# A change to a kernel

A Trainium2 kernel in raw Bass. Each change is traced through the code before it is run; then its result is given, and at the end why.

## The inputs

From the reference program:

~~~python
D_MODEL = 1024
BATCH = 1
SEQ = 256
DEPTH = 2
CTX_LEN = 256
GRID_W = 64
ROPE_BASE = 10000.0
EPS = 1e-6
DA_HEADS = 4
DA_DIM = 64
DA_VDIM = 2 * DA_DIM
Q_BLOCK = 128
SW_HEADS = 8
SW_KV_HEADS = 2
SW_GROUP = SW_HEADS // SW_KV_HEADS
SW_DIM = 64
WINDOW = 128
RT_HEADS = 4
RT_KDIM = 64
RT_VDIM = 128
RT_CHUNK = 128
BRANCH_W = 512
N_BRANCH = 3
SPLIT_SIZES = (
    DA_HEADS * 2 * DA_DIM, DA_HEADS * 2 * DA_DIM, DA_HEADS * DA_VDIM,
    SW_HEADS * SW_DIM, SW_KV_HEADS * SW_DIM, SW_KV_HEADS * SW_DIM,
    RT_HEADS * RT_KDIM, RT_HEADS * RT_KDIM, RT_HEADS * RT_VDIM,
    RT_HEADS * RT_VDIM,
    N_BRANCH * D_MODEL,
)
D_IN = sum(SPLIT_SIZES)
N_EXPERTS = 16
N_GROUPS = 4
EXPERTS_PER_GROUP = N_EXPERTS // N_GROUPS
TOP_K = 2
D_EXPERT = 512
kernel_name = "hybrid_diffusion_trunk_diffattn_swa_retnet_groupmoe"
_drawn_inputs = setup_inputs
def setup_inputs(seed: int = 0) -> dict:
    key = jax.random.key(seed)
    ks = jax.random.split(key, 24)
    nrm = lambda k, shape, s: jax.random.normal(k, shape, jnp.float32) * s
    L, D, E, F = DEPTH, D_MODEL, N_EXPERTS, D_EXPERT
    gamma_logit = jnp.log(2.0 ** (5.0 + jnp.arange(RT_HEADS, dtype=jnp.float32)) - 1.0)
    return {
        "x": nrm(ks[0], (BATCH, SEQ, D), 1.0),
        "c": nrm(ks[1], (BATCH, D), 1.0),
        "ctx": nrm(ks[2], (BATCH, CTX_LEN, D), 1.0),
        "c_ctx": nrm(ks[3], (D,), 1.0),
        "w_ada": nrm(ks[4], (L, D, 6 * D), 0.5 * D ** -0.5),
        "b_ada": nrm(ks[5], (L, 6 * D), 0.01),
        "norm_mix_g": 1.0 + nrm(ks[6], (L, D), 0.05),
        "norm_ffn_g": 1.0 + nrm(ks[7], (L, D), 0.05),
        "w_in": nrm(ks[8], (L, D, D_IN), D ** -0.5),
        "diff_lambda": nrm(ks[9], (L, 4, DA_DIM), 0.1),
        "diff_subln_g": 1.0 + nrm(ks[10], (L, DA_VDIM), 0.05),
        "swa_sink": nrm(ks[11], (L, SW_HEADS), 0.5),
        "ret_decay": gamma_logit + nrm(ks[12], (L, 2, RT_HEADS), 0.1),
        "ret_gn_g": 1.0 + nrm(ks[13], (L, RT_HEADS * RT_VDIM), 0.05),
        "w_branch": nrm(ks[14], (L, N_BRANCH, BRANCH_W, D), BRANCH_W ** -0.5),
        "w_out": nrm(ks[15], (L, D, D), D ** -0.5),
        "router_w": nrm(ks[16], (D, E), D ** -0.5),
        "router_b": nrm(ks[17], (E,), 0.01),
        "w_exp_gate": nrm(ks[18], (L, E, D, F), D ** -0.5),
        "w_exp_up": nrm(ks[19], (L, E, D, F), D ** -0.5),
        "w_exp_down": nrm(ks[20], (L, E, F, D), F ** -0.5),
        "final_g": 1.0 + nrm(ks[21], (D,), 0.05),
    }
def setup_inputs(seed=0):
    import zlib
    import numpy as np
    out = dict(_drawn_inputs(seed))
    spreads = {}
    factors = {'swa_sink': 8.0}
    for name, (base, spread) in spreads.items():
        noise = np.random.default_rng([zlib.crc32(name.encode()), seed]).standard_normal(out[name].shape)
        drawn = base * np.exp(spread * noise) if base else spread * noise
        out[name] = jnp.asarray(drawn.astype(out[name].dtype))
    for name, factor in factors.items():
        out[name] = (out[name] * factor).astype(out[name].dtype)
    return out
~~~

## The kernel

This version passes the check below. Parts that the changes do not touch are left out, as marked.

~~~python
import math
from contextlib import ExitStack
import numpy as np
import concourse.bass as bass
from concourse import mybir
ALU = mybir.AluOpType
ACT = mybir.ActivationFunctionType
AX = mybir.AxisListType
F32 = mybir.dt.float32
BF16 = mybir.dt.bfloat16
I32 = mybir.dt.int32
P = 128
D = 1024
KD = D // P
SEQ = 256
CTX = 256
TOK = CTX + SEQ
NT = TOK // P
XT = CTX // P
DEPTH = 2
GRID_W = 64
EPS = 1e-6
HD = 64
SCALE = HD ** -0.5
DA_H, SW_H, SW_KV, RT_H = 4, 8, 2, 4
WINDOW = P
BW = 512
KB = BW // P
EXPERTS = 16
GROUPS = 4
FE = 512
KF = FE // P
COLS = 256
RING = 6
TILE = KD * COLS
CAPS = ((P,) * 4 + (96,) * 6 + (64,) * 6, (64,) * EXPERTS)
# ... lines 37 to 40 left out
MODS = 6 * KD
# ... lines 42 to 48 stand in the diff
DIRECT = 8
C_ID, C_COS, C_SIN, C_TRI, C_ONE, C_TOK, C_MUP, C_MLO, C_E, C_PRI, C_TIE, C_NUM, C_END = (int(v) for v in np.cumsum(
    [0, P, SEQ, SEQ, P, P, 2 * NT, P, P, EXPERTS, EXPERTS, EXPERTS, P]))
TAB = 384
def shape_constants():
# ... lines 54 to 56 left out
    rows, cols = (t // GRID_W).astype(np.float32), (t % GRID_W).astype(np.float32)
# ... lines 58 to 90 left out
    pieces, at, col = [], 0, 0
# ... lines 92 to 94 left out
        at, col = at + w, col + FE * w // P
    return pieces
def stores(cap):
    return sum(n for _, _, n, _ in token_pieces(cap))
def weight_tiles():
    order, slots, expert_slots = [], [], []
    last, fills = [None] * RING, [0] * RING
    at = 0
    def add(key):
        nonlocal at
        s = at % RING
        fills[s] += 1
        order.append(key)
        slots.append((s, fills[s], last[s]))
        last[s] = key
        at += 1
# ... lines 111 to 135 left out
        at = 2 * first
# ... lines 137 to 140 left out
        self.engine, self.sem, self.n = engine, sem, 0
# ... lines 142 to 145 left out
class Moe:
    def __init__(self, sem, name):
# ... lines 148 to 156 left out
        self.hidT_kept = sem(name + "_hidden_kept")
# ... lines 158 to 164 stand in the diff
        self.idx = sem(name + "_tokens_in")
        self.rows = sem(name + "_rows_in")
        self.weights = sem(name + "_weights_in")
        self.rowsT = sem(name + "_rows_turned")
        self.kept = sem(name + "_rows_kept")
# ... lines 170 to 176 left out
        self.y = sem(name + "_y_out")
def trunk(nc, x, c, ctx, c_ctx, w_ada, b_ada, norm_mix_g, norm_ffn_g, w_in, diff_lambda, diff_subln_g,
# ... lines 179 to 195 left out
    with ExitStack() as stack:
        def sb(name, cols, dt=F32):
            return stack.enter_context(nc.sbuf_tensor(name, [P, cols], dt))
        def sem(name):
            return stack.enter_context(nc.semaphore(name))
        res = sb("residual", NT * D)[:, :].rearrange("p (t d) -> p t d", t=NT)
        hT = sb("hT", KD * TOK)[:, :].rearrange("p (k t) -> p k t", k=KD)
# ... lines 203 to 205 left out
        mods = sb("mods", DEPTH * 2 * 2 * KD)[:, :].rearrange("p (l c m) -> p l c m", l=DEPTH, c=2)
# ... lines 207 to 218 left out
        rstd = sb("rstd", NT)
# ... lines 220 to 236 left out
        top, wsel, dest = small("top", 1), small("wsel", 2), small("dest", 2)
# ... lines 238 to 248 left out
        def region(at, n):
            assert at + n <= ARENA
            return arena[:, at:at + n]
        def chunks(at, k, n=TOK):
            return region(at, k * n).rearrange("p (k t) -> p k t", k=k)
        cqT, ckT, cv, cg = chunks(2048, 2), chunks(3072, 2), chunks(4096, NT, BW), chunks(0, NT, BW)
# ... lines 255 to 259 left out
        bk_raw = region(20992, TOK)
        rope_tmp = chunks(23040, 2, SEQ)
        fin_tmp = [region(14848, BW), None, region(23552, BW)]
# ... lines 263 to 269 stand in the diff
        lam_in = region(0, DEPTH * 4 * HD)
        lam_t = region(512, DEPTH * 2 * HD)
        rows_in = chunks(1024, 2, P)
# ... lines 273 to 280 left out
        f_tok = chunks(19968, NT - XT, D)
        ffn_row = chunks(6144, 4, D)
        h_tok = chunks(10240, NT, D)
# ... lines 284 to 290 stand in the diff
        ident = cst[:, C_ID:C_ID + P]
# ... lines 292 to 299 left out
        PC_SUB, PC_GN = 0, DEPTH
        ps = stack.enter_context(nc.psum_tensor("ps", [P, 8, 512], F32))
# ... lines 302 to 304 left out
        expert_in = [[sem(f"expert_{name}{way}_in") for name in ("gate", "up", "down")] for way in range(2)]
        ada_ready = sem("ada_ready")
        ident_in, cond_in, bias_in = sem("ident_in"), sem("cond_in"), [sem(f"bias{n}_in") for n in range(4)]
# ... lines 308 to 311 left out
        lam_exp, gam_ready = sem("lam_exp"), sem("gam_ready")
# ... lines 313 to 321 stand in the diff
        max_ready, divided = sem("max_ready"), sem("probs_divided")
# ... lines 323 to 328 left out
        g1_in, ffn_in, g2_in, fg_in = sem("g1_rows_in"), sem("ffn_rows_in"), sem("g2_rows_in"), sem("fg_row_in")
# ... lines 330 to 339 left out
        picked = [sem(f"results_of_tile{i}_in") for i in range(NT)]
        x_done, f_ready, out_done = sem("x_done"), sem("final_ready"), sem("out_done")
        y_scaled = sem("y_scaled")
        moe = Moe(sem, "moe")
        more = [More(sem, f"more{l}") for l in range(DEPTH)]
# ... lines 345 to 351 stand in the diff
        def projections(l):
# ... lines 353 to 355 left out
            def turned(col, dst, n, toks, keeper):
                for i in range(n):
                    c = col + P * i
                    out.append((c // COLS, "T", c % COLS, P, dst[:, i, :], toks, keeper))
            def rows(col, dst, width, first, keeper):
                for c in range(col, col + width, COLS):
# ... lines 362 to 370 stand in the diff
            rows(BV, bv, P, 0, "dve")
# ... lines 372 to 375 left out
        jobs = [projections(l) for l in range(DEPTH)]
# ... lines 377 to 379 left out
        n_jobs = [len(js) for js in jobs]
# ... lines 381 to 395 left out
        def released(eng, l, i):
            c = units[l][i][0] == "c"
            eng.wait_ge(c_masked if c else exps_ready, of_kind(l, i, "c" if c else "ab"))
# ... lines 399 to 405 stand in the diff
            stream, at = [], 0.0
            def add(cost, *entry):
                nonlocal at
                stream.append((entry, at))
                at += cost
            def job(i):
                wt, form, _, width, _, tok, _ = jobs[l][i]
# ... lines 413 to 432 stand in the diff
                    for g in range(1, ADA_GROUPS):
# ... lines 434 to 471 left out
            after[nc + nb + na + 1] += [("roots", 0)] + [("norm", 0, t) for t in range(first_tile(l), NT)]
# ... lines 473 to 480 left out
            for entry, t in stream:
                while steps and steps[0][0] <= t:
                    plan.append(steps.pop(0)[1])
                plan.append(entry)
            return plan + [entry for _, entry in steps]
# ... lines 486 to 494 stand in the diff
        def slot(n):
# ... lines 496 to 503 left out
        def arrived(eng, n):
            return eng.wait_ge(slot_in[slots[n][0]], 16 * slots[n][1])
        def multiplied(key):
            kind, l, j = key
# ... lines 508 to 514 stand in the diff
            if kind == "out":
                return wo_ready, 2 * before(nq, l + 1)
            return (moe.gate, moe.up, moe.down)[j], EXPERTS * l + EXPERTS - 1
# ... lines 518 to 524 stand in the diff
            k = KF if j == 2 else KD
# ... lines 526 to 539 left out
        def _(sp):
# ... lines 541 to 577 left out
            for l in range(DEPTH):
                t0 = first_tile(l)
                conds = (0, 1) if t0 == 0 else (1,)
# ... lines 581 to 587 stand in the diff
                for cnd in conds:
                    mod_row(l, cnd, 2, g_row[:, cnd, :], g1_in)
                for cnd in conds:
# ... lines 591 to 673 left out
        def _(pe):
# ... lines 675 to 691 left out
            def mods_turn(l):
                pe.wait_ge(mods_row, ADA_GROUPS * l + 1)
                for q in range(4):
                    last = pe.transpose(ps[:, 7, P * q:P * (q + 1)], mod_rows(l, 0)[:, 0, P * q:P * (q + 1)], ident)
                last.then_inc(mods_turned, 1)
            pe.wait_ge(ident_in, 16)
            pe.wait_ge(cond_in, 32)
            pe.transpose(ps[:, 0, 0:2 * KD], rows_in[0:2 * KD, 0, :], ident[0:2 * KD, 0:2 * KD]).then_inc(cols_turned, 1)
            pe.wait_ge(cond_ready, 1)
            for j in range(DIRECT):
                ada_tile(0, j)
# ... lines 703 to 723 stand in the diff
                    n = banked[l].index(("job", i))
# ... lines 725 to 737 stand in the diff
                def scores(i):
# ... lines 739 to 741 left out
                    if i == 0 or units[l][i - 1][0] != kind:
                        of = made_before(l, kind)
                        pe.wait_ge(proj_act, before(n_act, l) + sum(j[6] != "dve" for j in of))
                        pe.wait_ge(proj_dve, before(n_dve, l) + sum(j[6] == "dve" for j in of))
# ... lines 746 to 827 left out
# ... lines 828 to 834 stand in the diff
                        pe.wait_ge(fin_done, 2 * l + 2)
                        bank = 2 + j
# ... lines 837 to 854 left out
                def branch(v, k):
                    b_n, m = divmod(v - GB * l, KD)
                    n = place[("branch", l, 4 * BRANCH_ORDER[b_n] + m // 2)]
                    if k == 0:
                        if m % 2 == 0:
                            arrived(pe, n)
                        if m == 0 and b_n == 1:
                            pe.wait_ge(o_kept, base + sum(u[0] != "a" for u in units[l]))
# ... lines 863 to 870 left out
# ... lines 871 to 877 stand in the diff
                        unit(*at)
                    elif what == "turn_o":
                        turn_o(*at)
# ... lines 881 to 1040 left out
        def _(act):
# ... lines 1042 to 1053 left out
            for cnd, at in ((1, 0), (0, KD)):
                ins = act.activation(cond[:, :, 1 - cnd], ps[:, 0, at:at + KD], ACT.Silu)
            ins.then_inc(cond_ready, 1)
            sq = 0
            def squares(ready, junk_at, of, to=NT):
                nonlocal sq
                for t in range(of, to):
                    ready(t)
                    if sq:
                        act.wait_ge(sq_ready, sq)
                    act.activation(junk_at, res[:, t, :], ACT.Square, accum_out=ss[:, t:t + 1]).then_inc(sq_ready, 1)
                    sq += 1
                act.wait_ge(sq_ready, sq)
                act.activation(rstd[:, of:to], ss[:, of:to], ACT.Sqrt, bias=eps[:, :], scale=1.0 / D)\
                   .then_inc(std_ready, 1)
# ... lines 1069 to 1074 stand in the diff
                    if l > 0:
# ... lines 1076 to 1093 stand in the diff
                        act.wait_ge(gam_ready, 1)
                    for f in range(2):
                        if h >= 1:
                            act.wait_ge(ret_done, RT_H * l + h)
# ... lines 1098 to 1101 left out
                rope = before(n_rope, l)
                def job(i):
                    nonlocal rope
# ... lines 1105 to 1111 stand in the diff
                        return
                    n = tok.stop - tok.start
                    if rope >= 2:
                        act.wait_ge(rope_done, rope - 1)
                    for half in range(0, P, 2 * HD // 4):
                        other = half + 32 if half % HD == 0 else half - 32
                        act.activation(rope_tmp[half:half + 32, rope % 2, :], bank[other:other + 32, n - SEQ:n], ACT.Copy)
                    act.activation(dst[:, tok], bank[:, 0:n], ACT.Copy).then_inc(proj_act, 1)
                    rope += 1
# ... lines 1121 to 1136 left out
                def keep_turned(i):
# ... lines 1138 to 1143 left out
                    act.activation(probT[:, 0:n], ps[:, 4, 0:n], ACT.Copy).then_inc(pt_act, 1)
# ... lines 1145 to 1147 left out
                def branch_roots(b):
                    act.wait_ge(fin_sq, 2 * l + (1 if b == 2 else 2))
                    a, r = (ssc, rsc) if b == 2 else (ssh, rsh)
                    act.activation(r[:, t0:NT, :], a[:, t0:NT, :], ACT.Sqrt, bias=eps[:, :], scale=1.0 / P)\
# ... lines 1152 to 1158 stand in the diff
                    if b == 2:
                        ins = act.activation(dst, src, ACT.Copy, scale=p_col[:, PC_GN + KB * l + j:PC_GN + KB * l + j + 1])
                    else:
                        ins = act.activation(dst, src, ACT.Copy, scale=p_col[:, PC_SUB + l:PC_SUB + l + 1])
                    ins.then_inc(oT_ready, 1)
                def gate(v):
# ... lines 1165 to 1167 left out
                    act.activation(sig[:, v % 2, P * t0:TOK], ps[:, 0, P * t0:TOK], ACT.Tanh, scale=0.5).then_inc(sig_ready, 1)
# ... lines 1169 to 1174 stand in the diff
                        exps(*at)
                    elif what == "cols":
                        act.wait_ge(cols_turned, 2)
                        act.activation(p_col[:, :], ps[:, 6, 0:NCOL], ACT.Copy).then_inc(cols_kept, 1)
# ... lines 1179 to 1183 left out
                    elif what == "store_mods":
                        store_mods(act, *at)
                        for cap in sorted(set(CAPS[l]) - {P}):
                            slots_of = [s for s in range(EXPERTS) if CAPS[l][s] == cap]
                            rows = y_v[slots_of[0]:slots_of[-1] + 1, cap:P, :].rearrange("e q d -> q e d")
# ... lines 1189 to 1221 left out
                def rows_of_expert(i):
                    act.wait_ge(moe.rowsT, EXPERTS * l + i + 1)
                    keep_rows(cap_of(l, i)).then_inc(moe.rowsT_act, 1)
# ... lines 1225 to 1233 stand in the diff
                    for p, (at, wid, n, _) in enumerate(token_pieces(cap)):
# ... lines 1235 to 1241 stand in the diff
                for i in range(EXPERTS):
                    k, cols = EXPERTS * l + i, FE * cap_of(l, i) // P
# ... lines 1244 to 1246 left out
                    act.activation(silu_e[:, 0:cols], ps[:, 0, 0:cols], ACT.Silu).then_inc(moe.silu, 1)
# ... lines 1248 to 1252 left out
                largest = act.value_load(count_i[0:1, 0:1], min_val=0, max_val=TOK)
# ... lines 1254 to 1260 stand in the diff
                            act.wait_ge(m.rowsT, k)
                            keep_rows(MORE).then_inc(m.kept, 1)
                            act.wait_ge(m.up, k)
                            act.activation(silu_e[:, 0:256], ps[:, 0, 0:256], ACT.Silu).then_inc(m.silu, 1)
# ... lines 1265 to 1276 stand in the diff
        def _(dve):
# ... lines 1278 to 1315 left out
            def modulation(l, g):
# ... lines 1317 to 1322 left out
                ins = dve.tensor_tensor(row, ps[:, 7, :], row, ALU.add)
                if g != 1:
                    step(ins)
                    part = slice(P // 2, P) if g == 0 else slice(0, P // 2)
                    ins = dve.scalar_tensor_tensor(out=row[part, :], in0=row[part, :], scalar=1.0, in1=gain[part, l, :],
                                                   op0=ALU.add, op1=ALU.mult)
                ins.then_inc(mods_row, 1)
            def keep_mods(l):
# ... lines 1331 to 1356 stand in the diff
                        step(dve.tensor_tensor(ret_t[:, f, :], ret_t[:, f, :], ret_c[:, 2 + f, :], ALU.mult))
                    dve.tensor_tensor(ret_tab[:, h, :, :].rearrange("p j u -> p (j u)"), ret_t[:, 0, :], ret_t[:, 1, :],
                                      ALU.add).then_inc(ret_done, 1)
                def roped(dst, is_bk, n):
# ... lines 1361 to 1364 left out
                    if is_bk:
                        dve.wait_ge(rope_done, n + 1)
                        for kv in range(SW_KV):
                            for half in range(2):
                                ins = dve.tensor_copy(bkT[HD * half:HD * (half + 1), kv, :],
                                                      dst[HD * kv:HD * (kv + 1), :])
                                step(ins) if (kv, half) != (1, 1) else ins.then_inc(bk_done, 1)
                rope = before(n_rope, l)
                def job(i):
                    nonlocal rope
                    wt, form, at, width, dst, tok, keep = jobs[l][i]
                    if keep == "dve":
# ... lines 1377 to 1383 stand in the diff
                        rope += 1
                base = before(n_units, l)
                def maxima(i):
# ... lines 1387 to 1392 left out
                    if kind == "c":
                        if i >= 2:
                            dve.wait_ge(o_ready, g - 1)
                        for j in range(2):
                            for half in range(nk // 256):
                                near, at, cols = (t < XT) == (half == 0), P * (t % XT), slice(256 * half, 256 * (half + 1))
# ... lines 1399 to 1508 left out
                for what, *at in plans[l]:
                    if what == "job" and at[1] == KD - 1:
# ... lines 1511 to 1516 stand in the diff
                        mixers_constants()
                    elif what == "table":
# ... lines 1519 to 1535 left out
                for t in range(t0, NT):
                    cnd = int(t >= XT)
                    for half in range(2):
                        v = 2 * before(nq, l) + 2 * (t - t0) + half
                        cols = slice(512 * half, 512 * (half + 1))
# ... lines 1541 to 1543 left out
                        step(dve.tensor_tensor(mix_tmp[:, cols], ps[:, 4 + half, :], g_row[:, cnd, cols], ALU.mult))
                        dve.tensor_tensor(res[:, t, cols], res[:, t, cols], mix_tmp[:, cols], ALU.add)\
# ... lines 1546 to 1552 stand in the diff
                    step(dve.scalar_tensor_tensor(out=h_tok[:, t, :], in0=res[:, t, :], scalar=rstd[:, t:t + 1],
                                                  in1=ffn_row[:, cnd, :], op0=ALU.mult, op1=ALU.mult))
# ... lines 1555 to 1635 left out
                def rows_of_expert(i):
                    dve.wait_ge(moe.rowsT, EXPERTS * l + i + 1)
                    keep_rows(cap_of(l, i)).then_inc(moe.rowsT_dve, 1)
                def hidden_of_expert(i):
                    dve.wait_ge(moe.hidT, EXPERTS * l + i + 1)
                    keep_hidden(cap_of(l, i)).then_inc(moe.hidT_kept, 1)
                def results_of_expert(i):
                    k, cap = EXPERTS * l + i, cap_of(l, i)
# ... lines 1644 to 1652 stand in the diff
                    if i > 0:
# ... lines 1654 to 1656 left out
                    dve.tensor_tensor(hid_e[:, 0:cols], silu_e[:, 0:cols], ps[:, 1, 0:cols], ALU.mult).then_inc(moe.hid, 1)
# ... lines 1658 to 1664 left out
# ... lines 1665 to 1671 stand in the diff
                            dve.wait_ge(m.rowsT, k)
                            keep_rows(MORE).then_inc(m.kept, 1)
# ... lines 1674 to 1676 left out
# ... lines 1677 to 1684 stand in the diff
                    y1, y2 = y_tok[:, i, 0, :], y_tok[:, i, 1, :]
                    step(dve.scalar_tensor_tensor(out=y2, in0=y2, scalar=wsel[:, i, 1:2], in1=y1,
# ... lines 1687 to 1694 stand in the diff
                step(dve.reciprocal(rstd[:, t:t + 1], rstd[:, t:t + 1]))
                dve.scalar_tensor_tensor(out=f_tok[:, t - XT, :], in0=res[:, t, :], scalar=rstd[:, t:t + 1],
                                         in1=fg_row, op0=ALU.mult, op1=ALU.mult).then_inc(f_ready, 1)
        @block.gpsimd
        def _(pool):
# ... lines 1700 to 1719 left out
            for l in range(DEPTH):
# ... lines 1721 to 1730 left out
                pool.wait_ge(listed, 32 * before(nq, l + 1))
# ... lines 1732 to 1734 left out
                for i in range(1, EXPERTS):
                    pool.wait_ge(moe.rowsT, EXPERTS * l + i)
# ... lines 1737 to 1743 stand in the diff
                    rounds = P * nq[l] // MORE
# ... lines 1745 to 1768 left out
def kernel(**inputs):
# ... lines 1770 to 1777 left out
    for name, a in values:
        arrays[f"in_{name}"] = a
        args.append(nc.dram_tensor(f"in_{name}", a.shape, _mybir.dt.from_np(a.dtype), kind="ExternalInput").ap())
# ... lines 1781 to 1784 left out
~~~

## The check

Each version is built for the chip and then run in the instruction-level simulator with its race detector on. The run must end, and the outputs must be finite and agree with the reference within bounds. A version can fail by a data race, a semaphore race, a deadlock, NaN or inf, wrong values, a read of memory that it has not written, or a refusal by the build. The simulator fills memory that was never written with NaN and refuses most reads of bytes that still belong to an earlier tile. The race detector takes semaphore waits and drains, with what follows from them, as order. Queue order serves between TensorE's matmuls and transposes, except in the row-tile case below; on another engine it does not order a compute instruction's write after an earlier compute instruction's read, whatever the distance. It also counts as data races, when nothing orders them, two engines on one PSUM bank and 32-partition quadrant, reads included; two matmuls from different row tiles of one tiling mode into one bank and quadrant; and two Pool instructions in which different Q7 cores both read or both write the same 16 partitions, the cores being counted from each operand's start partition. A wait on an engine's compute instruction covers its earlier compute instructions. Most reads of SBUF or PSUM bytes last written under another tensor's name are refused, padding included.

## Change 1, to the kernel above

~~~diff
--- before.py
+++ after.py
@@ -42,7 +42,8 @@
 AQ, AK, AV, BQ, BK, BV, CQ, CK, CV, CG, GATES = (int(v) for v in np.cumsum(
     [0, 512, 512, 512, 512, 128, 128, 256, 256, 512, 512]))
 W_IN_TILES = GATES // COLS
-IN_ORDER = tuple(range(CQ // COLS, W_IN_TILES)) + tuple(range(BQ // COLS, CQ // COLS)) + tuple(range(BQ // COLS))
+IN_ORDER = (tuple(range(CV // COLS, CG // COLS)) + tuple(range(CQ // COLS, CV // COLS)) + tuple(range(CG // COLS, W_IN_TILES))
+            + tuple(range(BQ // COLS, CQ // COLS)) + tuple(range(BQ // COLS)))
 ADA_GROUPS = 3
 ADA_TILES = ADA_GROUPS * KD
 ADA_W = MODS * P // ADA_GROUPS
@@ -158,7 +159,7 @@
         self.y_act = sem(name + "_y_kept_act")
         self.y_dve = sem(name + "_y_kept_dve")
         self.rows = sem(name + "_rows_in")
-        self.y = sem(name + "_y_out")
+        self.y = [sem(f"{name}_y_out{way}") for way in range(2)]
 class More:
     def __init__(self, sem, name):
         self.go = sem(name + "_go")
@@ -263,7 +264,7 @@
         oT = [chunks(12288, KB), chunks(20992, KB), chunks(2048, KB)]
         yT = [region((4096 if m < 4 else 16896) + TOK * m, TOK) for m in range(KD)]
         sig = chunks(23040, 2, TOK)
-        xn = chunks(18944, NT, D)
+        diag = chunks(1280, NT, P)
         junk = region(14336, 512).bitcast(BF16)
         ret_c = region(15872, 8 * TAB).rearrange("p (a u) -> p a u", a=4)
         ret_t = chunks(18944, 2, 2 * TAB)
@@ -284,7 +285,7 @@
         junk2 = region(17920, 512).bitcast(BF16)
         second_set = [region(20992, 2 * TILE), region(3072, 2 * TILE), region(3072 + 2 * TILE, 2 * TILE)]
         rows_e, rowsT_e = region(0, D), chunks(1024, KD, P)
-        y_e = region(2048, D)
+        y_e, y_odd = region(2048, D), region(11264, D)
         mix_tmp = region(2048, D)
         y_tok = region(3072, 2 * NT * D).rearrange("p (t c d) -> p t c d", t=NT, c=2)
         silu_e, hid_e, hidT_e = region(14336, FE), region(14848, FE), chunks(15360, KF, P)
@@ -313,9 +314,8 @@
         mods_a = sem("mods_a_ready")
         mods_turned, mods_out = sem("mods_turned"), sem("mods_out")
         ret_pow, ret_done = sem("ret_pow"), sem("ret_done")
-        sq_ready, std_ready, xn_ready = sem("sq_ready"), sem("std_ready"), sem("xn_ready")
-        rstd_ready = sem("rstd_ready")
-        xn_turned, h_act, h_dve = sem("xn_turned"), sem("h_kept_act"), sem("h_kept_dve")
+        sq_ready, std_ready, diag_ready = sem("sq_ready"), sem("std_ready"), sem("diag_ready")
+        x_turned, h_act, h_dve = sem("x_turned"), sem("h_kept_act"), sem("h_kept_dve")
         proj_ready, proj_act, proj_dve = sem("proj_ready"), sem("proj_kept_act"), sem("proj_kept_dve")
         rope_done, bk_done = sem("rope_done"), sem("bk_done")
         s_ready, c_masked, exps_ready = sem("scores_ready"), sem("c_masked"), sem("exps_ready")
@@ -345,7 +345,7 @@
         dve_step, pool_step = sem("dve_step"), sem("pool_step")
         nq = [NT - first_tile(l) for l in range(DEPTH)]
         def roots(l, n):
-            return sum(2 + q for q in nq[:l]) + n
+            return sum(NT + q for q in nq[:l]) + n
         rows_of = [1 if first_tile(l) else 2 for l in range(DEPTH)]
         def before(counts, l):
             return sum(counts[:l])
@@ -362,9 +362,11 @@
                     w = min(COLS, width)
                     part = dst[:, :, c - col:c - col + w]
                     out.extend((c // COLS, "tok", c % COLS, w, part, t, keeper) for t in range(first, NT))
+            for t in range(NT):
+                for c in range(CV, CG, COLS):
+                    out.append((c // COLS, "tok", c % COLS, COLS, cv[:, :, c - CV:c - CV + COLS], t, "dve"))
             turned(CQ, cqT, 2, q, "dve")
             turned(CK, ckT, 2, k, "dve")
-            rows(CV, cv, BW, 0, "dve")
             rows(CG, cg, BW, first_tile(l), "silu")
             turned(BQ, bqT, 4, q, "rope")
             out.append((BK // COLS, "T", BK % COLS, P, bk_raw, k, "bk"))
@@ -399,7 +401,6 @@
         def keys(unit):
             return CTX if unit[2] < XT else TOK
         GB = 3 * KD
-        NORM = 2 * KD
         def mixer_plan(l):
             q_cols = TOK - P * first_tile(l)
             us = lambda n: max(n / 512 * 0.858, 0.224)
@@ -413,20 +414,27 @@
                 for k in range(KD):
                     add(us(tok.stop - tok.start if form == "T" else width), "job", i, k)
             begins, ada = {}, iter(range(DIRECT, ADA_TILES))
+            for t in (0, "mods", 1, 2, 3) if l == 0 else (0, 1, 2, 3):
+                if t == "mods":
+                    add(0.45, "mods_turn", 0)
+                    continue
+                add(1.7, "turn_in", t)
+                for i in ((), (0,), (1, 2), (3, 4, 5, 6, 7))[t]:
+                    job(i)
+            if l == 0:
+                add(0.1, "cols")
             for n, wt in enumerate(IN_ORDER):
                 begins[n] = at
-                mine = [i for i, j in enumerate(jobs[l]) if j[0] == wt]
-                if (l, n) == (0, 1):
-                    add(0.1, "cols")
-                if 1 <= n <= RT_H:
-                    add(0, "powers", n - 1)
+                mine = [i for i, j in enumerate(jobs[l]) if j[0] == wt and i >= 2 * NT]
+                if 2 <= n < 2 + RT_H:
+                    add(0, "powers", n - 2)
                 for i in mine:
                     job(i)
                     if n >= W_IN_TILES - 2 and mine.index(i) % 2 == 1:
                         j = 2 * (n - (W_IN_TILES - 2)) + mine.index(i) // 2
                         add(0.45, "turn_o", 2, j)
-                if 1 <= n <= RT_H:
-                    add(0, "table", n - 1)
+                if 2 <= n < 2 + RT_H:
+                    add(0, "table", n - 2)
                 if l == 0:
                     for _ in range(ada_after(n) - ada_after(n - 1)):
                         add(0.858, "ada", 0, next(ada))
@@ -486,9 +494,17 @@
         plans = [mixer_plan(l) for l in range(DEPTH)]
         banked = [[("job", e[1]) if e[0] == "job" else ("turn_o", e[2]) for e in plan
                    if (e[0] == "job" and e[2] == 0) or e[:2] == ("turn_o", 2)] for plan in plans]
+        def bank_of(l, n):
+            if n < 2 * NT:
+                return ((0, 1, 6), (0, 1, 6, 7))[l][n % (3 + l)]
+            return n % 2
         def kept(l, n):
             what, i = banked[l][n]
             return (oT_ready, 2 * KB * l + i + 1) if what == "turn_o" else kept_by(l, i)
+        def kept_ahead(eng, l, n):
+            same = [m for m in range(n) if bank_of(l, m) == bank_of(l, n)]
+            if same:
+                eng.wait_ge(*kept(l, same[-1]))
         def made_before(l, kind):
             end = {"c": IN_ORDER.index(BQ // COLS), "b": IN_ORDER.index(0), "a": W_IN_TILES}[kind]
             return [j for j in jobs[l] if IN_ORDER.index(j[0]) < end]
@@ -508,7 +524,7 @@
             if kind == "ada":
                 return ada_ready, ADA_TILES * l + j + 1
             if kind == "in":
-                return proj_ready, before(n_jobs, l) + sum(IN_ORDER.index(job[0]) <= IN_ORDER.index(j) for job in jobs[l])
+                return proj_ready, before(n_jobs, l) + max(i for i, job in enumerate(jobs[l]) if job[0] == j) + 1
             if kind in ("gate", "branch"):
                 return (gate_ready if kind == "gate" else br_ready,
                         GB * l + KD * BRANCH_ORDER.index(j // 4) + 2 * (j % 4) + 2)
@@ -518,7 +534,13 @@
         def cap_of(l, i):
             return CAPS[l][RUN[l][i]]
         def stored(l, i):
-            return 16 * (sum(stores(c) for m in range(l) for c in CAPS[m]) + sum(stores(cap_of(l, m)) for m in range(i + 1)))
+            return 16 * (sum(stores(cap_of(m, n)) for m in range(l) for n in range(i % 2, EXPERTS, 2))
+                         + sum(stores(cap_of(l, n)) for n in range(i % 2, i + 1, 2)))
+        def all_stored(eng, l):
+            for i in (EXPERTS - 2, EXPERTS - 1):
+                eng.wait_ge(moe.y[i % 2], stored(l, i))
+        def y_of(i):
+            return y_odd if i % 2 else y_e
         def in_two_banks(l, i):
             return sum(c > 64 for m in range(l) for c in CAPS[m]) + sum(cap_of(l, m) > 64 for m in range(i + 1))
         def expert_weights(l, i, j):
@@ -581,7 +603,7 @@
                 while order[n] != ("out", l, 0):
                     load(n)
                     n += 1
-                    if n == DIRECT + 1:
+                    if n == DIRECT + 2:
                         late_params()
                 sp.wait_ge(oT_ready, 2 * KB * (l + 1))
                 sp.wait_ge(mods_out, 64 * (l + 1))
@@ -703,21 +725,16 @@
             for l in range(DEPTH):
                 t0 = first_tile(l)
                 lo = t0 * P
-                for u in range(NORM):
-                    cnd, k = divmod(u, KD)
-                    if k == 0:
-                        pe.wait_ge(xn_ready, NT * l + 2 * cnd + 2)
-                    if u == 4 and l == 0:
-                        mods_turn(0)
-                    if u >= 4:
-                        v = NORM * l + u - 4
-                        pe.wait_ge(h_act if v % 2 else h_dve, v // 2 + 1)
-                    for i in range(2):
-                        last = pe.transpose(ps[:, u % 4, P * i:P * (i + 1)],
-                                            xn[:, 2 * cnd + i, P * k:P * (k + 1)], ident)
-                    last.then_inc(xn_turned, 1)
-                pe.wait_ge(h_act, KD * (l + 1))
-                pe.wait_ge(h_dve, KD * (l + 1))
+                def turn_in(t):
+                    pe.wait_ge(diag_ready, NT * l + t + 1)
+                    if t >= 2:
+                        pe.wait_ge(h_act, NT * l + t - 1)
+                        pe.wait_ge(h_dve, NT * l + t - 1)
+                    for k in range(KD):
+                        last = pe.matmul(ps[:, 2 + 2 * (t % 2) + k // 4, P * (k % 4):P * (k % 4 + 1)],
+                                         res[:, t, P * k:P * (k + 1)], diag[:, t, :], start=True, stop=True)
+                        if k % 4 == 3:
+                            last.then_inc(x_turned, 1)
                 base = before(n_units, l)
                 def job(i, k):
                     wt, form, at, width, dst, tok, keep = jobs[l][i]
@@ -725,13 +742,16 @@
                     w = kview(place[("in", l, wt)])
                     if k == 0:
                         arrived(pe, place[("in", l, wt)])
-                        if n >= 2:
-                            pe.wait_ge(*kept(l, n - 2))
+                        kept_ahead(pe, l, n)
+                        if i < 2 * NT:
+                            pe.wait_ge(h_act, NT * l + tok + 1)
+                            pe.wait_ge(h_dve, NT * l + tok + 1)
+                    bank = bank_of(l, n)
                     if form == "T":
-                        last = pe.matmul(ps[:, n % 2, 0:tok.stop - tok.start], w[:, k, at:at + width], hT[:, k, tok],
+                        last = pe.matmul(ps[:, bank, 0:tok.stop - tok.start], w[:, k, at:at + width], hT[:, k, tok],
                                          start=(k == 0), stop=(k == KD - 1))
                     else:
-                        last = pe.matmul(ps[:, n % 2, 0:width], hT[:, k, P * tok:P * (tok + 1)], w[:, k, at:at + width],
+                        last = pe.matmul(ps[:, bank, 0:width], hT[:, k, P * tok:P * (tok + 1)], w[:, k, at:at + width],
                                          start=(k == 0), stop=(k == KD - 1))
                     if k == KD - 1:
                         last.then_inc(proj_ready, 1)
@@ -828,7 +848,7 @@
                 def turn_o(b, j):
                     if b == 2:
                         n = banked[l].index(("turn_o", j))
-                        pe.wait_ge(*kept(l, n - 2))
+                        kept_ahead(pe, l, n)
                         pe.wait_ge(fin_done, 2 * l + 1)
                         bank = n % 2
                     else:
@@ -871,7 +891,10 @@
                 for what, *at in plans[l]:
                     if what == "job":
                         job(*at)
+                    elif what == "turn_in":
+                        turn_in(*at)
                     elif what == "cols":
+                        pe.wait_ge(proj_dve, 6)
                         pe.wait_ge(param_in, 16 * PARAMS)
                         pe.transpose(ps[:, 6, 0:NCOL], rows_in[0:NCOL, 1, :], ident[0:NCOL, 0:NCOL]).then_inc(cols_turned, 1)
                     elif what == "unit":
@@ -1069,6 +1092,9 @@
             act.wait_ge(eps_set, 1)
             def tile_done(l, i):
                 act.wait_ge(x_done, before(nq, l) + i + 1)
+            def scale_first(l, i):
+                act.wait_ge(picked[i], 32 * (l + 1))
+                act.activation(y_tok[:, i, 0, :], y_tok[:, i, 0, :], ACT.Copy, scale=wsel[:, i, 0:1]).then_inc(y_scaled, 1)
             for l in range(DEPTH):
                 t0 = first_tile(l)
                 def ready(t):
@@ -1076,18 +1102,30 @@
                         tile_done(l - 1, t - first_tile(l - 1))
                     elif t in (0, XT):
                         act.wait_ge(x_in if t else ctx_in, 16)
-                for cnd in range(2):
-                    squares(ready, junk, XT * cnd, XT * (cnd + 1))
-                    act.wait_ge(rstd_ready, 2 * l + cnd + 1)
-                    for t in range(XT * cnd, XT * (cnd + 1)):
-                        act.activation(xn[:, t, :], res[:, t, :], ACT.Copy, scale=rstd[:, t:t + 1]).then_inc(xn_ready, 1)
-                act.wait_ge(mods_a, l + 1)
-                for u in range(1, NORM, 2):
-                    cnd, k = divmod(u, KD)
-                    act.wait_ge(xn_turned, NORM * l + u + 1)
-                    act.activation(hT[:, k, 2 * P * cnd:2 * P * (cnd + 1)], ps[:, u % 4, 0:2 * P], ACT.Identity,
-                                   bias=mods[:, l, cnd, k:k + 1], scale=mods[:, l, cnd, KD + k:KD + k + 1])\
-                       .then_inc(h_act, 1)
+                def keep_in(t):
+                    cnd = t // XT
+                    act.wait_ge(mods_a, l + 1)
+                    act.wait_ge(x_turned, 2 * (NT * l + t + 1))
+                    for k in range(4, KD):
+                        ins = act.activation(hT[:, k, P * t:P * (t + 1)], ps[:, 3 + 2 * (t % 2), P * (k - 4):P * (k - 3)],
+                                             ACT.Identity, bias=mods[:, l, cnd, k:k + 1],
+                                             scale=mods[:, l, cnd, KD + k:KD + k + 1])
+                    ins.then_inc(h_act, 1)
+                if l == 0:
+                    for t in range(NT):
+                        squares(ready, junk, t, t + 1)
+                else:
+                    scale_first(l - 1, 0)
+                    scale_first(l - 1, 1)
+                    squares(ready, junk, 0, 1)
+                    scale_first(l - 1, 2)
+                    scale_first(l - 1, 3)
+                    keep_in(0)
+                    squares(ready, junk, 1, 2)
+                    squares(ready, junk, 2, 3)
+                    keep_in(1)
+                    keep_in(2)
+                    squares(ready, junk, 3, 4)
                 def powers(h):
                     if h == 0:
                         act.wait_ge(ret_in, 16 * (l + 1))
@@ -1105,7 +1143,7 @@
                     wt, form, at, width, dst, tok, keep = jobs[l][i]
                     if keep == "dve":
                         return
-                    bank = ps[:, banked[l].index(("job", i)) % 2, :]
+                    bank = ps[:, bank_of(l, banked[l].index(("job", i))), :]
                     act.wait_ge(proj_ready, before(n_jobs, l) + i + 1)
                     if keep == "silu":
                         act.activation(dst[:, tok, :], bank[:, 0:width], ACT.Silu).then_inc(proj_act, 1)
@@ -1152,7 +1190,7 @@
                        .then_inc(fin_std, 1)
                 def keep_o(b, j):
                     act.wait_ge(o_turned, 2 * KB * l + KB * (b == 0) + j + 1)
-                    bank = banked[l].index(("turn_o", j)) % 2 if b == 2 else 2 + j
+                    bank = bank_of(l, banked[l].index(("turn_o", j))) if b == 2 else 2 + j
                     src, dst = ps[:, bank, P * t0:TOK], oT[b][:, j, P * t0:TOK]
                     if (l, b, j) == (0, 2, 0):
                         act.wait_ge(cols_scaled, 1)
@@ -1169,6 +1207,8 @@
                 for what, *at in plans[l]:
                     if what == "job" and at[1] == KD - 1:
                         job(at[0])
+                    elif what == "turn_in" and (l == 0 or at[0] == NT - 1):
+                        keep_in(*at)
                     elif what == "unit":
                         unit(*at)
                     elif what == "exps":
@@ -1225,9 +1265,9 @@
                 def results_of_expert(i):
                     k, cap = EXPERTS * l + i, cap_of(l, i)
                     act.wait_ge(moe.down, k + 1)
-                    if k > 0:
-                        act.wait_ge(moe.y, stored(l, i - 1))
-                    act.activation(y_e[:, 0:512], ps[:, 5, :], ACT.Copy).then_inc(moe.y_act, 1)
+                    if k > 1:
+                        act.wait_ge(moe.y[i % 2], stored(l, i - 2))
+                    act.activation(y_of(i)[:, 0:512], ps[:, 5, :], ACT.Copy).then_inc(moe.y_act, 1)
                     act.wait_ge(moe.y_act, k + 1)
                     if cap > 64:
                         act.wait_ge(moe.y_dve, in_two_banks(l, i))
@@ -1235,7 +1275,7 @@
                         cols = D // n
                         for part in range(n):
                             act.dma_start(y_v[RUN[l][i], at:at + wid, cols * part:cols * (part + 1)],
-                                          y_e[wid * part:wid * (part + 1), 512 * p:512 * p + cols]).then_inc(moe.y, 16)
+                                          y_of(i)[wid * part:wid * (part + 1), 512 * p:512 * p + cols]).then_inc(moe.y[i % 2], 16)
                 if l + 1 < DEPTH:
                     act.wait_ge(mods_out, 64 * (l + 2))
                 rows_of_expert(0)
@@ -1254,7 +1294,7 @@
                 with act.If(largest > MORE):
                     m = more[l]
                     rounds = P * nq[l] // MORE
-                    act.wait_ge(moe.y, stored(l, EXPERTS - 1))
+                    all_stored(act, l)
                     with act.Fori(0, EXPERTS) as s:
                         with act.Fori(1, rounds) as r:
                             k = s * (rounds - 1) + r
@@ -1265,12 +1305,10 @@
                             act.wait_ge(m.down, k)
                             act.activation(y_e[:, 0:512], ps[:, 5, :], ACT.Copy).then_inc(m.y_kept, 1)
                             act.wait_ge(m.y, k * 32)
-                for n in range(nq[l]):
-                    act.wait_ge(picked[n], 32 * (l + 1))
-                    act.activation(y_tok[:, n, 0, :], y_tok[:, n, 0, :], ACT.Copy, scale=wsel[:, n, 0:1])\
-                       .then_inc(y_scaled, 1)
             def ready(t):
                 tile_done(DEPTH - 1, t - XT)
+            for i in range(nq[DEPTH - 1]):
+                scale_first(DEPTH - 1, i)
             for t in range(XT, NT):
                 squares(ready, junk2, t, t + 1)
         @block.vector
@@ -1331,26 +1369,26 @@
                 dve.wait_ge(mods_turned, l + 1)
                 dve.tensor_copy(mods[:, l, :, :].rearrange("p r (c q) -> p r c q", c=4),
                                 ps[:, 7, :].rearrange("p (q c r) -> p r c q", q=4, c=4)[:, 0:2, :, :]).then_inc(mods_a, 1)
-            def inverse_roots(l, cnd):
-                dve.wait_ge(std_ready, roots(l, cnd + 1))
-                part = rstd[:, XT * cnd:XT * (cnd + 1)]
-                dve.reciprocal(part, part).then_inc(rstd_ready, 1)
+            def diagonal(l, t):
+                dve.wait_ge(std_ready, roots(l, t + 1))
+                step(dve.reciprocal(rstd[:, t:t + 1], rstd[:, t:t + 1]))
+                dve.tensor_scalar(diag[:, t, :], ident, rstd[:, t:t + 1], None, ALU.mult).then_inc(diag_ready, 1)
+            def keep_in(l, t):
+                cnd = t // XT
+                dve.wait_ge(x_turned, 2 * (NT * l + t) + 1)
+                for k in range(4):
+                    ins = dve.tensor_scalar(hT[:, k, P * t:P * (t + 1)], ps[:, 2 + 2 * (t % 2), P * k:P * (k + 1)],
+                                            mods[:, l, cnd, KD + k:KD + k + 1], mods[:, l, cnd, k:k + 1], ALU.mult, ALU.add)
+                ins.then_inc(h_dve, 1)
             for l in range(DEPTH):
                 t0 = first_tile(l)
                 lo = P * t0
                 if l == 0:
-                    inverse_roots(0, 0)
-                inverse_roots(l, 1)
-                if l == 0:
+                    for t in range(NT):
+                        diagonal(0, t)
                     modulation(0, 0)
                     keep_mods(0)
-                dve.wait_ge(mods_a, l + 1)
-                for u in range(0, NORM, 2):
-                    cnd, k = divmod(u, KD)
-                    dve.wait_ge(xn_turned, NORM * l + u + 1)
-                    dve.tensor_scalar(hT[:, k, 2 * P * cnd:2 * P * (cnd + 1)], ps[:, u % 4, 0:2 * P],
-                                      mods[:, l, cnd, KD + k:KD + k + 1], mods[:, l, cnd, k:k + 1], ALU.mult, ALU.add)\
-                       .then_inc(h_dve, 1)
+                    dve.wait_ge(mods_a, 1)
                 def table(h):
                     dve.wait_ge(ret_pow, 2 * (RT_H * l + h + 1))
                     for f in range(2):
@@ -1377,7 +1415,7 @@
                         dve.wait_ge(proj_ready, before(n_jobs, l) + i + 1)
                         out_ap = dst[:, tok] if form == "T" else dst[:, tok, 0:width]
                         n = width if form == "tok" else tok.stop - tok.start
-                        dve.tensor_copy(out_ap, ps[:, banked[l].index(("job", i)) % 2, 0:n]).then_inc(proj_dve, 1)
+                        dve.tensor_copy(out_ap, ps[:, bank_of(l, banked[l].index(("job", i))), 0:n]).then_inc(proj_dve, 1)
                     elif keep != "silu":
                         dve.wait_ge(*kept_by(l, i))
                         roped(dst, keep == "bk", rope)
@@ -1511,6 +1549,8 @@
                         job(at[0])
                     elif what == "unit":
                         unit(*at)
+                    elif what == "turn_in" and (l == 0 or at[0] == NT - 1):
+                        keep_in(l, *at)
                     elif what == "divide":
                         after_exps(*at)
                     elif what == "cols":
@@ -1546,7 +1586,7 @@
                            .then_inc(x_mixed, 1)
                     if t > t0:
                         keep_h2(t - 1)
-                    dve.wait_ge(std_ready, roots(l, 2 + t - t0 + 1))
+                    dve.wait_ge(std_ready, roots(l, NT + t - t0 + 1))
                     step(dve.reciprocal(rstd[:, t:t + 1], rstd[:, t:t + 1]))
                     if t == t0:
                         dve.wait_ge(ffn_in, 32 * before(rows_of, l + 1))
@@ -1644,9 +1684,9 @@
                     if cap > 64:
                         cols = 512 if cap == P else D // 4
                         dve.wait_ge(moe.down, k + 1)
-                        if k > 0:
-                            dve.wait_ge(moe.y, stored(l, i - 1))
-                        dve.tensor_copy(y_e[:, 512:512 + cols], ps[:, 6, 0:cols]).then_inc(moe.y_dve, 1)
+                        if k > 1:
+                            dve.wait_ge(moe.y[i % 2], stored(l, i - 2))
+                        dve.tensor_copy(y_of(i)[:, 512:512 + cols], ps[:, 6, 0:cols]).then_inc(moe.y_dve, 1)
                 rows_of_expert(0)
                 for i in range(EXPERTS):
                     k, cols = EXPERTS * l + i, FE * cap_of(l, i) // P
@@ -1665,7 +1705,7 @@
                 with dve.If(largest > MORE):
                     m = more[l]
                     rounds = P * nq[l] // MORE
-                    dve.wait_ge(moe.y, stored(l, EXPERTS - 1))
+                    all_stored(dve, l)
                     with dve.Fori(0, EXPERTS) as s:
                         with dve.Fori(1, rounds) as r:
                             k = s * (rounds - 1) + r
@@ -1677,8 +1717,7 @@
                             dve.wait_ge(m.hidT, k)
                             keep_hidden(MORE).then_inc(m.hidT_kept, 1)
                             dve.wait_ge(m.y, k * 32)
-                dve.wait_ge(g2_in, 16 * before(rows_of, l + 1))
-                for i in range(n):
+                def combine(i):
                     t, cnd = t0 + i, int(t0 + i >= XT)
                     dve.wait_ge(picked[i], 32 * (l + 1))
                     dve.wait_ge(y_scaled, before(nq, l) + i + 1)
@@ -1687,8 +1726,23 @@
                                                   op0=ALU.mult, op1=ALU.add))
                     step(dve.tensor_tensor(y2, y2, g2_row[:, cnd, :], ALU.mult))
                     dve.tensor_tensor(res[:, t, :], res[:, t, :], y2, ALU.add).then_inc(x_done, 1)
-                    if l + 1 < DEPTH and i == XT:
-                        inverse_roots(l + 1, 0)
+                dve.wait_ge(g2_in, 16 * before(rows_of, l + 1))
+                if l + 1 < DEPTH:
+                    dve.wait_ge(mods_a, l + 2)
+                    combine(0)
+                    diagonal(l + 1, 0)
+                    combine(1)
+                    keep_in(l + 1, 0)
+                    diagonal(l + 1, 1)
+                    combine(2)
+                    keep_in(l + 1, 1)
+                    diagonal(l + 1, 2)
+                    combine(3)
+                    keep_in(l + 1, 2)
+                    diagonal(l + 1, 3)
+                else:
+                    for i in range(n):
+                        combine(i)
             dve.wait_ge(fg_in, 16)
             for t in range(XT, NT):
                 dve.wait_ge(std_ready, roots(DEPTH, t - XT + 1))
@@ -1737,7 +1791,7 @@
                     pool.sem_inc(pool_step, 1)
                     s = RUN[l][i]
                     gather(idx_all[:, s:s + 1], cap_of(l, i), moe.rows)
-                pool.wait_ge(moe.y, stored(l, EXPERTS - 1))
+                all_stored(pool, l)
                 largest = pool.value_load(count_i[0:1, 0:1], min_val=0, max_val=TOK)
                 with pool.If(largest > MORE):
                     m = more[l]
~~~

### Trace

1. The hunks, in diff order:
- `IN_ORDER` becomes w_in tiles 11, 12, 9, 10, 13, 14, 6, 7, 8, 0..5.
- `moe.y` becomes two semaphores.
- `xn` is replaced by `diag` at arena 1280..1792. `y_odd` is added at 11264..12288.
- `xn_ready`, `rstd_ready` and `xn_turned` go; `diag_ready` and `x_turned` come. `roots` counts NT per layer.
- The eight CV jobs become jobs 0..7, token-major. The plan gains `turn_in` and `mods_turn`, and `cols` moves behind the CV jobs; powers and tables move to n = 2..5.
- `bank_of` and `kept_ahead` are added. `multiplied` and `stored` are recounted, and `all_stored` is added. `late_params` moves one load later.
- PE gets `turn_in` in banks 2..5. ACT and DVE get `keep_in`. The end of layer 0's MoE is interleaved with layer 1's norm. Expert results alternate between `y_e` and `y_odd`.

2. Semaphore total: three names leave, `diag_ready`, `x_turned` and one extra `moe.y` enter. The total is unchanged.

3. Is `last = pe.matmul(..., res[:, t, P*k:...], diag[:, t, :], start=True, stop=True)` a scaled transpose? lhsT is [tokens, dims] and rhs is the [tokens, tokens] diagonal, so the output is [dims, tokens] with each token times rstd. Four such outputs of 128 fp32 columns fill one 2 KiB bank. The Trainium skill's PSUM page says a starting matmul clears bits over the bank but not data, and nothing accumulates here, so the neighbouring columns survive.

4. Banks for `turn_in`: t=0 uses 2,3; t=1 uses 4,5; t=2 uses 2,3 after `h_act` and `h_dve` >= NT*l+1; t=3 uses 4,5 after NT*l+2. DVE waits `x_turned` 2*(NT*l+t)+1, which is after k=3 in the even bank; PE is then in the odd bank, which only ACT reads after the second increment. No two engines share a bank.

5. CV job banks in layer 0: n=0..7 gives 0,1,6,0,1,6,0,1. Job 3 waits for job 0 kept, job 7 for job 4. At n=8, bank 0, the latest user is job 6. `cols` writes bank 6 last used by job 5, and `pe.wait_ge(proj_dve, 6)` covers jobs 0..5. In layer 1 the banks are 0,1,6,7,0,1,6,7, and n=8 waits for job 4. Bank 6 is next needed by units; the first `scores` waits for `proj_dve` over `made_before(l, "c")`, which includes all CV jobs. Could ada write bank 7 in layer 1? The printed ada entry is under `if l == 0`.

6. `h` coverage: job 0 (tile 0) comes after turn_in 1, jobs 1,2 (tiles 0,1) after turn_in 2, jobs 3..7 (tiles 1,2,2,3,3) after turn_in 3. Each waits `NT*l+tok+1`. Jobs 8 and later can read any tile of hT, and job 6 has already waited for tile 3.

7. Layer 0 start: ACT does four squares, DVE four `diagonal`s, then `modulation(0,0)` and `keep_mods(0)`, which waits for `mods_turned` 1. PE needs only `diag_ready` 1 before `turn_in(0)`, then runs `mods_turn`. DVE passes `mods_a`, and ACT's keep_in waits for it. PE's next bank 7 writer, an ada tile, comes after job 0's `h_dve` wait, hence after DVE read bank 7. There is no cycle.

8. Is `("mods_turn", 0)` dispatched once? PE's and DVE's dispatch lines for that name are left out. If DVE also answered it with `keep_mods`, `mods_a` would rise too early. Printed lines do not show this; it stays open.

9. Layer 1 entry, run by hand. ACT: scale 0, 1; squares 0 (x_done 1); scale 2, 3; keep_in 0 (x_turned 10); squares 1, 2; keep_in 1 (12); keep_in 2 (14); squares 3. DVE: combine 0, diag 0 (std from squares 0), combine 1, keep_in 0 (x_turned 9), diag 1, combine 2, keep_in 1 (11), diag 2, combine 3, keep_in 2 (13), diag 3. PE: turn_in 0, turn_in 1 (diag_ready 6), job 0 (h >= 5), turn_in 2 (diag_ready 7), jobs 1,2, turn_in 3. Squares 2 needs combine 2, which needs diag 1, which needs squares 1, already issued. Turn_in 2 needs job 0's weights and h >= 5, both earlier. Keep_in 3 then runs from the plan on both engines after jobs 0..2. Everything unwinds.

10. `std_ready`: layer 0 gives NT plus 4, layer 1 begins at 8, and `roots(1, t+1)` is 8+t+1. The ffn wait `NT + t - t0 + 1` and final `roots(DEPTH, ...)` agree.

11. Overlays. `diag` 1280..1792 starts where `rows_in` ends; in layer 1 it lies inside `rowsT_e`, whose last PE read precedes the picked results DVE waited for. It lies in `cg`, written only after CG jobs on PE, later than the diagonals' reads. Layer 1's `cv` 4096..6144 lies in `y_tok`; DVE's write waits for `proj_ready`, which follows h, ACT's squares and hence `x_done`, so the combines' reads are ordered. `junk` on `silu_e` follows an `x_done` wait, after DVE's last hidden product. `y_odd` starts at 11264, exactly the end of both `second_set` and `y_tok`; it covers h_tok tile 1, already stored before gathers can feed expert 1 down, though that store wait is in left-out lines.

12. `stored`: for k=16, `stored(1,-2)` has i%2=0 and `range(0,-1,2)` is empty, giving layer 0's even total; i=1 gives -1%2=1 and the odd total. ACT waits for way i%2 before issuing expert i's stores, so only one expert's stores are in flight per semaphore and no partial count from a later expert meets DVE's wait. `all_stored` uses experts 14 and 15, both full totals. The overflow path reuses `y_e` after it.

13. Weight ring: tiles 11 and 12 are both held across jobs 0..7; tile 11 is released at `proj_ready` 7, tile 12 at 8, matching `max(i)+1`, and the plan runs jobs in list order. If a ada tiles stand between the two in the load order, loading tile 12 needs item 3+a released, which deadlocks only for a >= 5. `ada_after` is left out, but 16 tiles over 15 steps make that unlikely. `late_params` after ten loads needs only early ada slots freed.

14. Tables: the last is added at n=5, and C units need B-start time. In layer 1 a step at exactly `begins[6]` goes ahead of table 3, since `steps[0][0] <= t`. Would head 3 be the first unit? The step times are left out. Earlier heads' tables sit well before.

15. Final weighing: every printed handoff closes. The riskiest new access is layer 1's `turn_in` and `cv` writes over banks and bytes of the ending MoE, closed by `diag_ready`, `h_act`/`h_dve` and `x_done`. The open items are in unprinted dispatch and timing lines and show no fault. The forecast is that the version should pass.

Verdict before the run: it passes the check (chance of passing: 77 in 100).

### Result

The version passed the check. It also gave the right result on a Trainium2 chip.

## Why change 1 passed

A near version failed with a semaphore race:

~~~text
SemaphoreRace: Activation (I-8072) waits for semaphore $219 moe_y_out >= 16, which can be met by Activation (I-8054) (incremented it to 16) and also by Activation (I-8064) (incremented it to 32): on hardware the wait may pass after either.
~~~

From that version to this one (the hunks that bear on the fault; 3 others are left out):

~~~diff
--- before.py
+++ after.py
@@ -160,5 +160,5 @@
         self.y_dve = sem(name + "_y_kept_dve")
         self.rows = sem(name + "_rows_in")
-        self.y = sem(name + "_y_out")
+        self.y = [sem(f"{name}_y_out{way}") for way in range(2)]
 class More:
     def __init__(self, sem, name):
@@ -535,5 +535,9 @@
             return CAPS[l][RUN[l][i]]
         def stored(l, i):
-            return 16 * (sum(stores(c) for m in range(l) for c in CAPS[m]) + sum(stores(cap_of(l, m)) for m in range(i + 1)))
+            return 16 * (sum(stores(cap_of(m, n)) for m in range(l) for n in range(i % 2, EXPERTS, 2))
+                         + sum(stores(cap_of(l, n)) for n in range(i % 2, i + 1, 2)))
+        def all_stored(eng, l):
+            for i in (EXPERTS - 2, EXPERTS - 1):
+                eng.wait_ge(moe.y[i % 2], stored(l, i))
         def y_of(i):
             return y_odd if i % 2 else y_e
@@ -1263,5 +1267,5 @@
                     act.wait_ge(moe.down, k + 1)
                     if k > 1:
-                        act.wait_ge(moe.y, stored(l, i - 2))
+                        act.wait_ge(moe.y[i % 2], stored(l, i - 2))
                     act.activation(y_of(i)[:, 0:512], ps[:, 5, :], ACT.Copy).then_inc(moe.y_act, 1)
                     act.wait_ge(moe.y_act, k + 1)
@@ -1272,5 +1276,5 @@
                         for part in range(n):
                             act.dma_start(y_v[RUN[l][i], at:at + wid, cols * part:cols * (part + 1)],
-                                          y_of(i)[wid * part:wid * (part + 1), 512 * p:512 * p + cols]).then_inc(moe.y, 16)
+                                          y_of(i)[wid * part:wid * (part + 1), 512 * p:512 * p + cols]).then_inc(moe.y[i % 2], 16)
                 if l + 1 < DEPTH:
                     act.wait_ge(mods_out, 64 * (l + 2))
@@ -1682,5 +1686,5 @@
                         dve.wait_ge(moe.down, k + 1)
                         if k > 1:
-                            dve.wait_ge(moe.y, stored(l, i - 2))
+                            dve.wait_ge(moe.y[i % 2], stored(l, i - 2))
                         dve.tensor_copy(y_of(i)[:, 512:512 + cols], ps[:, 6, 0:cols]).then_inc(moe.y_dve, 1)
                 rows_of_expert(0)
~~~

The place most easily broken is the reuse of `y_e` and `y_odd`. With two buffers, expert i waits only for expert i-2's stores, so the stores of experts i-2 and i-1 may be in flight together.

The near version counted both on one `moe.y`. Its message says the wait `moe_y_out >= 16` of I-8072 can be met by I-8054 or by I-8064. Likely these are expert 2's wait, expert 0's store and expert 1's store; the message does not name the experts. Expert 2 could then overwrite `y_e` while expert 0's store still reads it.

The rule is in the message and in the Trainium skill's DMA page: two DMAs in flight on one semaphore can fill each other's count, so a slot whose wait does not count another slot's DMAs in flight with it needs its own.

Here `.then_inc(moe.y[i % 2], 16)` gives each buffer its own count, and `act.wait_ge(moe.y[i % 2], stored(l, i - 2))` stands before expert i's stores, so each semaphore has one expert's stores outstanding and the wait asks for their full sum. `stored` sums one parity only; for the waits at l=1, i=0 and i=1 its range over layer 1 is empty and layer 0's parity totals remain. DVE waits on the same pair, and `all_stored` takes both totals.

The new norm path holds through `diag_ready`, `x_turned`, `h_act`, `h_dve` and `kept_ahead`.

The trace in hindsight. The forecast was right. Step 12 decided it: it found one expert's stores in flight per semaphore and checked the parity sums at the layer boundary, which is exactly what the near version lacked.

Step 8 left the unprinted dispatch of `mods_turn` open, step 11 the `h_tok` store wait, step 13 guessed the ada spacing ("unlikely"), and step 14 left the order of table 3 and the first unit open. The pass shows no failure from any of them in the simulator; the separate chip run also gave the right result.

To carry over. When one staging buffer becomes two and the wait moves back from the previous store to the one before it, check whether stores of both buffers still increment one semaphore. If they do, and the uncounted store is ordered neither after the wait nor after the stores that the wait counts, the threshold no longer names which store finished; then recount each per-buffer total at the first trips of the next layer.
